# A change to a kernel

A Trainium2 kernel in raw Bass for eight cores. Each change is traced through the code before it is run; then its result is given, and at the end why.

## The inputs

From the reference program:

~~~python
D_MODEL = 1024
BATCH = 16
SEQ = 256
DEPTH = 1
DEC_BATCH = 8
DEC_SEQ = 1024
GRID_W = 64
CHUNK = 128
N_DIR = 2
H_RET = 4
DK_RET = 128
DV_RET = 256
H_M = 4
DH_M = 128
CONV_W = 3
D_FF = 2816
ROPE_BASE = 10000.0
EPS = 1e-6
GN_EPS = 1e-5
RET_QK = H_RET * DK_RET
RET_V = H_RET * DV_RET
M_W = H_M * DH_M
D_IN = 2 * RET_QK + 2 * RET_V + 4 * M_W + 2 * N_DIR * H_M + N_DIR * D_MODEL
def setup_inputs(seed: int = 0) -> dict:
    key = jax.random.key(seed)
    ks = iter(jax.random.split(key, 40))
    f32 = jnp.float32
    def nrm(shape, scale):
        return scale * jax.random.normal(next(ks), shape, f32)
    gam = 1.0 - 2.0 ** (-5.0 - jnp.arange(H_RET, dtype=f32))
    ret_logit0 = jnp.log(gam) - jnp.log1p(-gam)
    fb = jnp.linspace(3.0, 6.0, H_M, dtype=f32)
    fbias0 = jnp.concatenate([fb, fb])
    return {
        'x_prompt': nrm((BATCH, SEQ, D_MODEL), 1.0),
        'x_sample': nrm((DEC_BATCH, DEC_SEQ, D_MODEL), 1.0),
        'c': nrm((DEC_BATCH, D_MODEL), 1.0),
        'state_ret': nrm((DEC_BATCH, DEPTH, N_DIR, H_RET, DK_RET, DV_RET), 0.3),
        'state_mlstm_C': nrm((DEC_BATCH, DEPTH, N_DIR, H_M, DH_M, DH_M), 0.3),
        'state_mlstm_n': nrm((DEC_BATCH, DEPTH, N_DIR, H_M, DH_M), 0.3),
        'state_mlstm_m': nrm((DEC_BATCH, DEPTH, N_DIR, H_M), 0.5),
        'c_ctx': nrm((D_MODEL,), 1.0),
        'w_ada': nrm((DEPTH, D_MODEL, 9 * D_MODEL), D_MODEL ** -0.5),
        'b_ada': nrm((DEPTH, 9 * D_MODEL), 0.02),
        'norm_ffn1': 1.0 + nrm((DEPTH, D_MODEL), 0.02),
        'w1_ffn1': nrm((DEPTH, D_MODEL, D_FF), D_MODEL ** -0.5),
        'w3_ffn1': nrm((DEPTH, D_MODEL, D_FF), D_MODEL ** -0.5),
        'w2_ffn1': nrm((DEPTH, D_FF, D_MODEL), D_FF ** -0.5),
        'norm_mix': 1.0 + nrm((DEPTH, D_MODEL), 0.02),
        'w_in': nrm((DEPTH, D_MODEL, D_IN), D_MODEL ** -0.5),
        'conv_w': nrm((DEPTH, CONV_W, 2 * M_W), CONV_W ** -0.5),
        'conv_b': nrm((DEPTH, 2 * M_W), 0.02),
        'ret_decay_logit': ret_logit0[None, None, :] + nrm((DEPTH, N_DIR, H_RET), 0.01),
        'b_igate': nrm((DEPTH, N_DIR * H_M), 0.1),
        'b_fgate': fbias0[None, :] + nrm((DEPTH, N_DIR * H_M), 0.1),
        'ret_gn': 1.0 + nrm((DEPTH, RET_V), 0.02),
        'm_gn': 1.0 + nrm((DEPTH, M_W), 0.02),
        'w_ret_up': nrm((DEPTH, RET_V, D_MODEL), RET_V ** -0.5),
        'w_m_up': nrm((DEPTH, M_W, D_MODEL), M_W ** -0.5),
        'w_out': nrm((DEPTH, D_MODEL, D_MODEL), D_MODEL ** -0.5),
        'norm_ffn2': 1.0 + nrm((DEPTH, D_MODEL), 0.02),
        'w1_ffn2': nrm((DEPTH, D_MODEL, D_FF), D_MODEL ** -0.5),
        'w3_ffn2': nrm((DEPTH, D_MODEL, D_FF), D_MODEL ** -0.5),
        'w2_ffn2': nrm((DEPTH, D_FF, D_MODEL), D_FF ** -0.5),
        'norm_final': 1.0 + nrm((D_MODEL,), 0.02),
    }
~~~

## The kernel

This version passes the check below. Parts that the changes do not touch are left out, as marked.

~~~python
import numpy as np
from contextlib import ExitStack
import concourse.bass as bass
import concourse.mybir as mybir
from concourse.bass_utils import run_bass_kernel_spmd
F32 = mybir.dt.float32
BF16 = mybir.dt.bfloat16
AF = mybir.ActivationFunctionType
ALU = mybir.AluOpType
AX = mybir.AxisListType
D = 1024
DFF = 2816
T = 1536
NT = 12
# ... lines 15 to 28 left out
class Sig:
# ... lines 30 to 40 left out
    def after(self, key):
        return self.sem, self.value[key]
    def end(self):
        return self.sem, len(self.order) * self.step
# ... lines 45 to 48 left out
def build_program():
# ... lines 50 to 75 left out
    with ExitStack() as es:
# ... lines 77 to 89 left out
        mhalf = sb("mhalf", [128, NT], F32)
# ... lines 91 to 126 left out
        with ExitStack() as ph:
            qktok = sb("r_qktok", [128, NT, 2, 128], BF16, ph)
# ... lines 129 to 131 left out
        with ExitStack() as ph:
            wloc = sb("m_wloc", [128, NT, 8], F32, ph)
            rch = sb("m_rch", [128, NT, 8], F32, ph)
            flr = sb("m_flr", [128, NT, 8], F32, ph)
# ... lines 136 to 138 left out
            kmtok = sb("m_kmtok", [128, NT, 128], BF16, ph)
            with ExitStack() as gp:
                ig = sb("m_ig", [128, NT, 8], F32, gp)
                lf = sb("m_lf", [128, NT, 8], F32, gp)
                btok = sb("m_btok", [128, NT, 8], F32, gp)
                tot = sb("m_tot", [128, NT, 8], F32, gp)
                atok = sb("m_atok", [128, NT, 8], F32, gp)
                amax = sb("m_amax", [128, NT, 8], F32, gp)
                mprev = sb("m_mprev", [128, NT, 8], F32, gp)
                Mch = sb("m_Mch", [128, NT, 8], F32, gp)
                amaxc = sb("m_amaxc", [128, 1], F32, gp)
                diagA = sb("m_diagA", [128, 96], F32, gp)
            wv = sb("m_wv", [128, NT, 2, 130], BF16, ph)
            mos = sb("m_mos", [128, NT, 128], F32, ph)
            with ExitStack() as pr:
                rv = sb("r_rv", [128, NT, 256], BF16, pr)
# ... lines 155 to 166 left out
                rbn = sb("r_bn", [128, NT, 6], F32, pr)
                rmv = sb("r_mv", [128, NT, 2], F32, pr)
                rrs = sb("r_rs", [128, NT], F32, pr)
                rnm = sb("r_nm", [128, NT], F32, pr)
                rbS = sb("r_rbS", [128, 8, 256], BF16, pr)
            with ExitStack() as pm:
# ... lines 173 to 175 left out
                hac = sb("m_hac", [128, NT, 128], F32, pm)
# ... lines 177 to 180 left out
                mbn = sb("m_bn", [128, NT, 6], F32, pm)
                mmv = sb("m_mv", [128, NT, 2], F32, pm)
                mrs = sb("m_rs", [128, NT], F32, pm)
                mnm = sb("m_nm", [128, NT], F32, pm)
                hbf = sb("m_hbf", [128, NT, 128], BF16, pm)
        rt = [y[:].rearrange("p (t a f) -> p t a f", t=2, a=4) for y in ycv[0:2]]
        def rgs_of(h, ts):
            first = ts.start if isinstance(ts, slice) else ts
            if first < 8:
                return rgs[h % 2][:, ts, :]
            place = rgs[2] if h % 2 == 1 else kmtok[:, 0:8, :].rearrange("p (a b) n -> p a (b n)", a=4)
            return place[:, slice(ts.start - 8, ts.stop - 8), :] if isinstance(ts, slice) else place[:, ts - 8, :]
        def rv_of(h, t):
            if h % 2 == 1 or t >= 8:
                return rv[:, t, :]
            return ycv[2 + t // 4][:].bitcast(BF16)[:, t % 4 * 256:(t % 4 + 1) * 256]
        def rb_of(q, j=None):
            r = rbS[:, 4 * q:4 * q + 4, :] if q < 2 else rbP
            return r if j is None else r[:, j, :]
        def qm_of(h, a, b):
            return qmT2[:, a:b] if h % 2 == 1 and b <= 1024 else qmT[:, a:b]
# ... lines 202 to 208 stand in the diff
            merged = sb("merged", [128, 8, T], BF16, ph)
            norm_mem(2, ph)
        s0t, s1t = ycv[0:2], ycv[2:4]
        mx.close()
        xflat = xT[:].rearrange("p g a t -> p (g a t)")
        oall = xflat[:, 0:3072].rearrange("p (t n) -> p t n", t=NT)
        Sbf = xflat[:, 3072:5120].bitcast(BF16).rearrange("p (v d n) -> p v d n", v=8, d=2)
        Spb = xflat[:, 5120:5632].bitcast(BF16).rearrange("p (q d n) -> p q d n", q=2, d=2)
        Sst = [xflat[:, 5632 + i * 512:6144 + i * 512].rearrange("p (d n) -> p d n", d=2) for i in range(2)]
        Spr = [xflat[:, 6656 + i * 512:7168 + i * 512].rearrange("p (d n) -> p d n", d=2) for i in range(2)]
        kw = xflat[:, 7680:9216].bitcast(BF16).rearrange("p (t d n) -> p t d n", t=NT, d=2)
        rbP = xflat[:, 11520:12032].bitcast(BF16).rearrange("p (t n) -> p t n", t=4)
        qfb = xflat[:, 9216:10752].bitcast(BF16).rearrange("p (d t) -> p d t", d=2)
# ... lines 222 to 228 stand in the diff
            hT[2] = [sb("hT2_%d" % f, [128, T], BF16, ph) for f in range(22)]
        def f2(a):
            return a[:].rearrange("p t c -> p (t c)")
        def sig(name, events, step=1):
            return Sig(nc, es, name, events, step)
        G3 = range(3)
        H4 = range(4)
        UNITS = [(i, g, q) for g in G3 for i in range(4) for q in range(2)] + [(i, g, q) for i in range(4, 11) for g in G3 for q in range(2)]
        UNIT_NO = {u: k for k, u in enumerate(UNITS)}
# ... lines 238 to 241 left out
        FILLS = (FFN_FILLS[0] + [(k, h) for h in H4 for k in ('rA', 'rB')]
# ... lines 243 to 280 left out
        d_xr = sig("d_xr", ['x'], 16)
# ... lines 282 to 286 left out
        O_NO = {k: i for i, k in enumerate(O_ALL)}
        HQ = [(h, q) for h in H4 for q in range(3)]
        BHQ = [(b, h, q) for b in 'rm' for h, q in HQ]
        SCAN = [(b, h, i) for b in 'rm' for h in H4 for i in range(11)]
        SCAN_NO = {k: i for i, k in enumerate(SCAN)}
        T_ORDER = []
        for h in H4:
            old = [('r', h - 1, q) for q in G3] if h > 0 else []
# ... lines 295 to 303 stand in the diff
        sc_ps = sig("sc_ps", BHQ)
        stm_ready = sig("stm_ready", BHQ)
        kv_ps = sig("kv_ps", SCAN)
        s_new = sig("s_new", [k for k in SCAN if k[2] < 7 or k[2] > 8])
        p_first = sig("p_first", [k for k in SCAN if k[2] in (7, 8)])
        o_ps = sig("o_ps", O_ALL)
        o_ready = sig("o_ready", O_ALL)
        HP6 = [(h, p) for h in H4 for p in range(6)]
        HT = [(h, t) for h in H4 for t in range(NT)]
# ... lines 313 to 355 left out
        HPAIR = [(h, j) for h in H4 for j in range(6)]
# ... lines 357 to 363 left out
        h_gate = sig("h_gate", HPAIR)
# ... lines 365 to 383 left out
        def gate_mixer(e):
            e.wait_ge(*y_ps[0].end())
            e.wait_ge(*ada_ps.end())
            e.wait_ge(*mod_ready.end())
            e.wait_ge(*u_ready[1].end())
        def gate_mscan(e):
            e.wait_ge(*r_ready.end())
            e.wait_ge(*t_done.after(('r', 3, 2)))
        def gate_merge(e):
            e.wait_ge(*t_done.end())
            e.wait_ge(*osc_out[0].end())
            e.wait_ge(*osc_out[1].end())
            e.wait_ge(*osm_out.end())
# ... lines 397 to 480 left out
        def pe_ret_vg(e, h, t):
# ... lines 482 to 486 left out
            elif h > 0:
                e.wait_ge(*rgs_ready.after((h - 1, NT - 2 + t)))
# ... lines 489 to 491 left out
        def pe_t_bank(e, key):
            if T_NO[key] > 0:
                e.wait_ge(*t_done.after(T_ORDER[T_NO[key] - 1]))
# ... lines 495 to 507 left out
        def pe_ret_sc(e, h, q):
            pe_sc_bank(e, 'r', h, q)
            e.wait_ge(*t_done.after(('qk', h, q)))
            for j in range(4):
                ts = t_slice(4 * q + j)
                ins = e.matmul(out=P[4][:, j * 128:(j + 1) * 128], lhsT=qkT[:, 1, ts], rhs=qkT[:, 0, ts], start=True, stop=True)
            ins.then_inc(*sc_ps.at(('r', h, q)))
        def pe_kv_bank(e, key):
            k = SCAN_NO[key]
            if k > 0:
                old = SCAN[k - 1]
                e.wait_ge(*(p_first if old[2] in (7, 8) else s_new).after(old))
# ... lines 520 to 561 left out
        def pe_gates_lin(e):
            e.wait_ge(*d_mG.after('w'))
            for t in range(NT):
# ... lines 565 to 646 left out
        def pe_m_x(e, h, c, w):
            v = slot(('mQ', h))[:, 0:2048].rearrange("p (k n) -> p k n", k=8)
            k = X_NO[(h, c, w)]
            if c == 0 and w == 0:
                e.wait_ge(*filled(('mQ', h)))
            if k >= 2:
                e.wait_ge(*x_free.after(X_ORDER[k - 2]))
            else:
                e.wait_ge(*(qkc_ready.after((3, 5)) if k == 0 else rgs_ready.after((3, 10))))
            o0, o1, i0, i1 = WIN[w]
            for kc in range(8):
                ins = e.matmul(out=P[k % 2][:, 0:i1 - i0], lhsT=v[:, kc, c * 128:(c + 1) * 128], rhs=uT[:, kc, i0:i1], start=(kc == 0), stop=(kc == 7))
            ins.then_inc(*x_ps.at((h, c, w)))
        def pe_m_vo(e, h, p):
            v = slot(('mV', h))[:, 0:2048].rearrange("p (k n) -> p k n", k=8)
            if p == 0:
                e.wait_ge(*filled(('mV', h)))
            e.wait_ge(*(wv_ready.after(HP6[HP6.index((h, p)) - 1]) if (h, p) != (0, 0) else rgs_ready.after((3, 11))))
            for j in range(2):
                for kc in range(8):
                    ins = e.matmul(out=P[2][:, j * 256:(j + 1) * 256], lhsT=uT[:, kc, t_slice(2 * p + j)], rhs=v[:, kc, :], start=(kc == 0), stop=(kc == 7))
            ins.then_inc(*vo_ps.at((h, p)))
        def pe_m_t(e, h, u):
            pe_t_bank(e, ('k', h, u))
            e.wait_ge(*msilu_ready.after((h, 1, 2 if u == 0 else 3)))
            a, b = PART[u]
            for t in range(a, b):
                ins = e.transpose(out=Pb[3][:, (t - a) * 128:(t - a + 1) * 128], in_=kmT[:, t_slice(t)], identity=identb[:])
            ins.then_inc(*t_ps.at(('k', h, u)))
        def pe_m_sc(e, h, q):
            pe_sc_bank(e, 'm', h, q)
            e.wait_ge(*msilu_ready.after((h, 1, 2 if q < 2 else 3)))
            for j in range(4):
                ts = t_slice(4 * q + j)
                ins = e.matmul(out=P[4][:, j * 128:(j + 1) * 128], lhsT=kmT[:, ts], rhs=qm_of(h, ts.start, ts.stop), start=True, stop=True)
            ins.then_inc(*sc_ps.at(('m', h, q)))
        def pe_m_cl(e, h, i):
            pe_kv_bank(e, ('m', h, i))
            if i in (0, 7):
                u = 0 if i == 0 else 1
                e.wait_ge(*t_done.after(('k', h, u)))
                e.wait_ge(*wcol.after((h, u)))
            tf, tb_ = (i, 7 - i) if i < 7 else ((8, 9), (10, 11), (9, 8), (11, 10))[i - 7]
            e.matmul(out=P[5][:, 0:130], lhsT=kmtok[:, tf, :], rhs=wv_of(h, tf, tf + 1)[:, 0, 0, :], start=True, stop=True)
            e.matmul(out=P[5][:, 130:260], lhsT=kmtok[:, tb_, :], rhs=wv_of(h, tb_, tb_ + 1)[:, 0, 1, :], start=True, stop=True).then_inc(*kv_ps.at(('m', h, i)))
# ... lines 692 to 708 left out
                    ins = e.matmul(out=o[:, d * 130:(d + 1) * 130], lhsT=qm_of(h, n * 128, n * 128 + 128), rhs=cross[d], start=False, stop=True)
            ins.then_inc(*o_ps.at(key))
        def pe_m_hm(e, h, u):
            pe_t_bank(e, ('hm', h, u))
            a, b = PART[u]
            e.wait_ge(*m_norm.after((h, b - 1)))
            for t in range(a, b):
                ins = e.transpose(out=Pb[3][:, (t - a) * 128:(t - a + 1) * 128], in_=hbf[:, t, :], identity=identb[:])
# ... lines 717 to 740 stand in the diff
                pe_m_cl(e, h, 9)
                pe_m_nd(e, h, 8)
                pe_m_nd(e, h, 9)
            elif at == 9:
                pe_m_cl(e, h, 10)
                pe_m_nd(e, h, 10)
                pe_m_nd(e, h, 11)
        def pe_m_a(e, h):
            at = 0
            for c in range(2):
                for w in range(3):
                    pe_m_x(e, h, c, w)
                    pe_ret_rest(e, 3, at) if h == 0 else pe_m_rest(e, h - 1, at)
                    at += 1
                    if 3 * c + w < 4:
                        pe_m_vo(e, h, 3 * c + w)
                        pe_ret_rest(e, 3, at) if h == 0 else pe_m_rest(e, h - 1, at)
                        at += 1
            if h == 0:
                for at in (11, 12, 13):
                    pe_ret_rest(e, 3, at)
        def pe_m_b(e, h):
            pe_m_x(e, h, 0, 3)
# ... lines 764 to 781 stand in the diff
                    pe_merge_gate(e, (at - 1) // 4, (at - 1) // 2 % 2)
                pe_m_rest(e, 3, at)
            pe_m_hm(e, 3, 0)
            pe_m_hm(e, 3, 1)
        def pe_merge_gate(e, k, i):
            dc, g = DG[k]
            rg = slot(('up', dc))
            e.wait_ge(*filled(('up', dc)))
# ... lines 790 to 942 left out
        def dve_decay(e):
# ... lines 944 to 963 left out
            e.wait_ge(*dec_act.end())
# ... lines 965 to 1048 left out
        def dve_ret_rest(e, h, at):
# ... lines 1050 to 1079 left out
        def dve_ret_a(e, h):
            dve_rope(e, h, 0)
            if h > 0:
                dve_ret_rest(e, h - 1, 0)
                dve_ret_rest(e, h - 1, 1)
# ... lines 1085 to 1087 left out
            if h > 0:
                for at in (2, 3, 4):
                    dve_ret_rest(e, h - 1, at)
# ... lines 1091 to 1093 left out
            if h > 0:
                for at in (5, 6, 7):
                    dve_ret_rest(e, h - 1, at)
# ... lines 1097 to 1100 left out
            if h > 0:
                dve_ret_rest(e, h - 1, 8)
            else:
                dve_gates_chain(e)
        def dve_ret_b(e, h):
# ... lines 1106 to 1108 left out
            if h > 0:
                dve_ret_rest(e, h - 1, 9)
# ... lines 1111 to 1115 left out
        def dve_gates_first(e):
            G3_ = P[4][:, 0:192].rearrange("p (t c) -> p t c", c=16)
            e.wait_ge(*g_pe.after('lin'))
            e.tensor_tensor(out=ig[:], in0=G3_[:, :, 0:8], in1=sm('bi').unsqueeze(1).to_broadcast([128, NT, 8]), op=ALU.add).then_inc(*g_dve.at('ig'))
            e.tensor_tensor(out=lf[:], in0=G3_[:, :, 8:16], in1=sm('bf').unsqueeze(1).to_broadcast([128, NT, 8]), op=ALU.add).then_inc(*g_dve.at('lfb'))
# ... lines 1121 to 1131 left out
        def dve_gates_chain(e):
# ... lines 1133 to 1143 left out
            for c in CHAIN:
                kind, d, i = c
                cs = slice(4 * d, 4 * d + 4)
                if kind == 's':
                    t = i if d == 0 else 7 - i
                    ts, nx = slice(t, t + 1), (slice(t + 1, t + 2) if d == 0 else slice(t - 1, t))
                    if i > 0:
                        e.wait_ge(*g_dve.after((('s', d, i - 1), 'next')))
                else:
                    ts = slice(8 + (i + d) % 2, 12, 2)
# ... lines 1154 to 1156 left out
                e.tensor_tensor(out=Mch[:, ts, cs], in0=amax[:, ts, cs], in1=mprev[:, ts, cs], op=ALU.max).then_inc(*g_dve.at((c, 'M')))
                e.wait_ge(*g_dve.after((c, 'M')))
                if kind == 'p' and i == 1:
                    e.tensor_tensor(out=mfin[:, :, cs], in0=tot[:, ts, cs], in1=Mch[:, ts, cs], op=ALU.add).then_inc(*g_dve.at((c, 'next')))
                elif not (kind == 's' and i == 7):
                    e.tensor_tensor(out=mprev[:, nx, cs], in0=tot[:, ts, cs], in1=Mch[:, ts, cs], op=ALU.add).then_inc(*g_dve.at((c, 'next')))
# ... lines 1163 to 1170 left out
        def dve_m_conv(e, h, c, w):
# ... lines 1172 to 1195 left out
        def dve_m_wv(e, h, p):
            e.wait_ge(*mos_ready.after((h, p)))
            if h > (1 if p < 4 else 0):
                e.wait_ge(*o_ps.after(('m', h - 2, 0) if p < 4 else ('m', h - 1, 11)))
            elif h == 0:
                e.wait_ge(*g_act.end())
            t = 2 * p
            vin = P[2][:].rearrange("p (t n) -> p t n", t=2)[:, :, 0:128]
            e.tensor_tensor(out=wv_of(h, t, t + 2)[:, :, :, 0:128], in0=vin.unsqueeze(2).to_broadcast([128, 2, 2, 128]),
                            in1=wloc[:, t:t + 2, h::4].unsqueeze(3).to_broadcast([128, 2, 2, 128]), op=ALU.mult).then_inc(*wv_ready.at((h, p)))
        def dve_m_wcol(e, h, u):
            a, b = PART[u]
            if h > (1 if u == 0 else 0):
                e.wait_ge(*o_ps.after(('m', h - 2, 0) if u == 0 else ('m', h - 1, 11)))
            e.tensor_copy(out=wv_of(h, a, b)[:, :, :, 128], in_=wloc[:, a:b, h::4]).then_inc(*wcol.at((h, u)))
# ... lines 1211 to 1221 left out
        def dve_m_s(e, h, i):
            e.wait_ge(*kv_ps.after(('m', h, i)))
            if i < 7:
                if i == 0:
                    e.wait_ge(*c_loaded.after(h))
                    if h > 0:
                        e.wait_ge(*cbf_ready.after((h - 1, 7)))
                else:
                    e.wait_ge(*cbf_ready.after((h, i - 1)))
                    e.wait_ge(*s_new.after(('m', h, i - 1)))
                src, dst = Cst[i % 2], Cst[(i + 1) % 2]
                tt = (i, 7 - i)
            else:
                src = dst = Cpr[i - 9]
                e.wait_ge(*p_first.after(('m', h, i - 2)))
                tt = ((9, 8), (11, 10))[i - 9]
            for d in range(2):
                dh = 4 * d + h
                ins = e.scalar_tensor_tensor(out=dst[:, d, :], in0=src[:, d, :], scalar=rch[:, tt[d], dh:dh + 1], in1=P[5][:, d * 130:(d + 1) * 130],
                                             op0=ALU.mult, op1=ALU.add)
            ins.then_inc(*s_new.at(('m', h, i)))
        def dve_m_den(e, h, j):
            a, b = PAIRS[j]
            ts = slice(a, b + 1, b - a)
            k = HPAIR.index((h, j))
            e.wait_ge(*o_ready.after(('m', h, O_ORDER[2 * j + 1])))
            if k >= 2:
                e.wait_ge(*h1_ready.after(HPAIR[k - 2]))
                e.wait_ge(*h_sum.after(HPAIR[k - 2]))
            den = nd[k % 2][:].rearrange("p s (d n) -> p s d n", d=2)[:, :, :, 128]
            e.scalar_tensor_tensor(out=rec[k % 2][:], in0=den, scalar=-1.0, in1=den, op0=ALU.mult, op1=ALU.max).then_inc(*den_abs.at((h, j)))
            e.wait_ge(*den_abs.after((h, j)))
            e.tensor_tensor(out=rec[k % 2][:], in0=rec[k % 2][:], in1=flr[:, ts, h::4], op=ALU.max).then_inc(*den_ready.at((h, j)))
            e.wait_ge(*den_ready.after((h, j)))
            e.reciprocal(out=rec[k % 2][:], in_=rec[k % 2][:]).then_inc(*rec_ready.at((h, j)))
        def dve_m_h(e, h, j):
            a, b = PAIRS[j]
            ts = slice(a, b + 1, b - a)
# ... lines 1260 to 1266 left out
            e.scalar_tensor_tensor(out=hac[:, ts, :], in0=mos_of(h, ts), scalar=1.0, in1=hac[:, ts, :], op0=ALU.add, op1=ALU.mult).then_inc(*h_gate.at((h, j)))
            e.wait_ge(*h_gate.after((h, j)))
# ... lines 1269 to 1274 left out
            for t in (a, b):
                ins = e.bn_aggr(out=mmv[:, t, :], in_=mbn[:, t, :])
            ins.then_inc(*m_agg.at((h, j)))
        def dve_m_nm(e, h, u):
            a, b = PART[u]
            e.wait_ge(*m_rstd.after((h, u)))
            if h > 0:
                e.wait_ge(*m_norm.after((h - 1, b - 1)))
# ... lines 1283 to 1386 stand in the diff
                s = k % 2
                e.wait_ge(*sig_ready.after((dc, g, 0)))
                e.wait_ge(*mg_ps.after((dc, g, 0)))
                e.tensor_tensor(out=s0t[s][:], in0=s0t[s][:], in1=P[mg_bank(k, 0)][:], op=ALU.mult).then_inc(*mg_ready.at((dc, g, 0)))
                e.wait_ge(*sig_ready.after((dc, g, 1)))
                e.wait_ge(*mg_ps.after((dc, g, 1)))
                e.tensor_tensor(out=s1t[s][:], in0=s1t[s][:], in1=P[mg_bank(k, 1)][:], op=ALU.mult).then_inc(*mg_ready.at((dc, g, 1)))
                e.wait_ge(*mg_ready.after((dc, g, 1)))
# ... lines 1395 to 1408 left out
        def gate_ffn2_h(e):
            e.wait_ge(*wo_ps.end())
# ... lines 1411 to 1471 left out
        def act_ffn(e, n):
            for k, u in enumerate(UNITS):
# ... lines 1474 to 1484 left out
                elif n == 2:
                    e.wait_ge(*wo_ps.end())
                e.activation(out=sa[n][k % 2][:], in_=P[2 * (k % 2)][:], func=AF.Silu).then_inc(*silu_ready[n].at(u))
            for k, (dc, g) in enumerate(YUNITS):
                if dc < 4:
                    continue
                if dc == 4:
                    if n == 0 and g == 0:
                        e.wait_ge(*ada_ps.end())
# ... lines 1494 to 1570 left out
        def act_ret_r(e, h, q):
            e.wait_ge(*t_ps.after(('r', h, q)))
            for c in range(2):
                ins = e.activation(out=rT[:, 2 * h + c, q * 512:(q + 1) * 512], in_=Pb[3][:, c * 512:(c + 1) * 512], func=AF.Identity,
                                   scale=sm('retgn', 2 * h + c, 2 * h + c + 1))
            ins.then_inc(*t_done.at(('r', h, q)))
        def act_ret_rest(e, h, at):
# ... lines 1578 to 1610 left out
        def act_ret_a(e, h):
            for t in range(8):
                act_ret_vg(e, h, t)
                if h > 0:
                    if t == 0 and h > 1:
                        act_ret_r(e, h - 2, 2)
                    for at in {0: (0,), 1: (1, 2), 2: (3,), 3: (4, 5), 4: (6,), 5: (7,), 6: (8,)}.get(t, ()):
                        act_ret_rest(e, h - 1, at)
# ... lines 1619 to 1624 left out
        def act_ret_b(e, h):
            if h > 0:
                act_ret_r(e, h - 1, 0)
# ... lines 1628 to 1635 left out
            if h > 0:
                act_ret_r(e, h - 1, 1)
            act_ret_sbf(e, h, 2)
            act_ret_vg(e, h, 10)
            if h > 0:
                act_ret_rest(e, h - 1, 9)
# ... lines 1642 to 1657 left out
        def act_m_mid(e, h, c, w):
            k = X_NO[(h, c, w)]
            ch = c * 4 + h
            o0, o1, i0, i1 = WIN[w]
            e.wait_ge(*x_ps.after((h, c, w)))
            if k >= 4:
                e.wait_ge(*msilu_ready.after(X_ORDER[k - 4]))
            e.activation(out=ycv[k % 4][:, 0:o1 - o0], in_=P[k % 2][:, o0 - i0:o1 - i0], func=AF.Identity, bias=sm('conv', ch * 4 + 3, ch * 4 + 4),
                         scale=sm('conv', ch * 4 + 1, ch * 4 + 2)).then_inc(*x_mid.at((h, c, w)))
        def act_m_silu(e, h, c, w):
            k = X_NO[(h, c, w)]
            o0, o1, i0, i1 = WIN[w]
            e.wait_ge(*x_free.after((h, c, w)))
            if h > 0:
                if c == 0 and (w == 3 or h > 1):
                    e.wait_ge(*o_ps.after(('m', h - 1, 11) if w == 3 else ('m', h - 2, 0)))
                if c == 1:
                    e.wait_ge(*t_ps.after(('k', h - 1, 0 if w < 3 else 1)))
                    e.wait_ge(*sc_ps.after(('m', h - 1, 1 if w < 3 else 2)))
# ... lines 1677 to 1686 stand in the diff
                         scale=0.5).then_inc(*mos_ready.at((h, p)))
        def act_m_t(e, h, u):
            a, b = PART[u]
            e.wait_ge(*t_ps.after(('k', h, u)))
            if h > 0:
                e.wait_ge(*kv_ps.after(('m', h - 1, 6 if u == 0 else 10)))
            e.activation(out=kmtok[:, a:b, :].rearrange("p t n -> p (t n)"), in_=Pb[3][:, 0:(b - a) * 128], func=AF.Copy).then_inc(*t_done.at(('k', h, u)))
        def act_m_cbf(e, h, v):
            if v == 0:
                e.wait_ge(*c_loaded.after(h))
                e.wait_ge(*c_zero.after('c'))
                if h > 0:
                    e.wait_ge(*o_ps.after(('m', h - 1, 0)))
            else:
                e.wait_ge(*s_new.after(('m', h, v - 1)))
            for d in range(2):
                t = v if d == 0 else 7 - v
                ins = e.activation(out=Cbf[:, v, d, :], in_=Cst[v % 2][:, d, :], func=AF.Identity, scale=rch[:, t, 4 * d + h:4 * d + h + 1])
            ins.then_inc(*cbf_ready.at((h, v)))
        def act_m_first(e, h, q):
            e.wait_ge(*kv_ps.after(('m', h, 7 + q)))
            if h > 0:
                e.wait_ge(*osc_out[q].after(h - 1))
                if q == 0:
                    e.wait_ge(*o_ps.after(('m', h - 1, 11)))
            e.activation(out=Cpr[q][:].rearrange("p d n -> p (d n)"), in_=P[5][:, 0:260], func=AF.Copy)
            for d in range(2):
                t = 8 + 2 * q + 1 - d
                ins = e.activation(out=Cpb[:, q, d, :], in_=P[5][:, d * 130:(d + 1) * 130], func=AF.Identity, scale=rch[:, t, 4 * d + h:4 * d + h + 1])
            ins.then_inc(*p_first.at(('m', h, 7 + q)))
# ... lines 1717 to 1732 left out
        def act_m_norm(e, h, t):
            e.wait_ge(*m_nm.after((h, t // 8)))
            if h > 0 and t in (0, 8):
                e.wait_ge(*t_ps.after(('hm', h - 1, t // 8)))
            e.activation(out=hbf[:, t, :], in_=hac[:, t, :], func=AF.Identity, bias=mnm[:, t:t + 1], scale=mrs[:, t:t + 1]).then_inc(*m_norm.at((h, t)))
        def act_m_hm(e, h, u):
            a, b = PART[u]
            e.wait_ge(*t_ps.after(('hm', h, u)))
            if h == 0 and u == 0:
                e.wait_ge(*qfb_ready.end())
                e.wait_ge(*sc_ps.after(('r', 3, 2)))
# ... lines 1744 to 1868 stand in the diff
            e.wait_ge(*mg_ps.after((dc, g, 2 + i)))
            if k >= 2:
                e.wait_ge(*mg_ready.after(DG[k - 2] + (2,)))
            else:
                e.wait_ge(*msilu_ready.end())
            e.activation(out=dst[:], in_=P[mg_bank(k, 2 + i)][:], func=AF.Sigmoid).then_inc(*sig_ready.at((dc, g, i)))
        def act_merge(e):
            for k in range(2, 24):
                act_merge_gate(e, k, 0)
                act_merge_gate(e, k, 1)
        def act_w_out(e):
            for g, dc in GD:
                if dc == 3 and g > 0:
                    act_rstd(e, 2, g - 1)
                if g == 0 and dc == 0:
                    e.wait_ge(*mg_ready.end())
# ... lines 1885 to 1914 left out
        def pool_ada(e, blk):
# ... lines 1916 to 1918 left out
            if blk == 4:
                e.wait_ge(*u_ready[0].end())
# ... lines 1921 to 1923 left out
        def ring_free(e, key):
# ... lines 1925 to 1927 left out
            old = FILLS[no - 4]
            if old[0] == 'w13':
                e.wait_ge(*up_ps[old[1]].after(((old[2], 2, 1), 1)))
            elif old[0] == 'w2':
                e.wait_ge(*y_ps[old[1]].after((old[2], 2)))
            elif old[0] == 'rA':
                e.wait_ge(*qk_ps.after((old[1], 5)))
            elif old[0] == 'rB':
                e.wait_ge(*vg_ps.after((old[1], NT - 1)))
            elif old[0] == 'mQ':
                e.wait_ge(*x_ps.after((old[1], 1, 3)))
            elif old[0] == 'mV':
                e.wait_ge(*vo_ps.after((old[1], 5)))
            elif old[0] == 'up':
                e.wait_ge(*mg_ps.after((old[1], 2, 1)))
            else:
                e.wait_ge(*wo_ps.after((2, old[1] * 4 + 3)))
# ... lines 1945 to 1956 left out
        def pool_ret_gate(e, h, q):
            ts = slice(4 * q, 4 * q + 4)
# ... lines 1959 to 1962 left out
            e.tensor_tensor(out=rb_of(q), in0=oall[:, ts, :], in1=rgs_of(h, ts), op=ALU.mult).then_inc(*r_ready.at((h, q)))
# ... lines 1964 to 2028 left out
        def sp_program(e):
# ... lines 2030 to 2039 left out
            for h in H4:
# ... lines 2041 to 2046 left out
                if h == 1:
                    e.wait_ge(*g_dve.end())
                    e.dma_start(out=osm_d, in_=mfin[0:1].rearrange("p a b -> p (a b)")).then_inc(*osm_out.at('osm'))
            sp_ret_out(e, 3)
            gate_mscan(e)
            for h in H4:
                if h > 0:
                    e.wait_ge(*cbf_ready.after((h - 1, 6)))
                    e.wait_ge(*s_new.after(('m', h - 1, 6)))
                e.dma_start(out=Cst[0][:, :, 0:129], in_=smc_d.rearrange("p (d h) v -> p h d v", d=2)[:, h]).then_inc(*c_loaded.at(h))
                if h > 0:
                    sp_m_out(e, h - 1)
            e.wait_ge(*o_ps.after(('m', 3, 0)))
            e.wait_ge(*h_gate.after((3, 3)))
            e.wait_ge(*osr_out[0].end())
            e.wait_ge(*osr_out[1].end())
            e.dma_start(out=xT[:], in_=xs_d).then_inc(*d_xr.at('x'))
            sp_m_out(e, 3)
            for g in G3:
                for half in range(2):
                    e.wait_ge(*tm_ready[3].after((g, 4 * half + 3)))
                    e.dma_start(out=y_d[:, g, 4 * half:4 * half + 4], in_=xT[:, g, 4 * half:4 * half + 4]).then_inc(*y_out.at((g, half)))
            e.wait_ge(*y_out.end())
            e.wait_ge(*osr_out[0].end())
            e.wait_ge(*osr_out[1].end())
            e.wait_ge(*osc_out[0].end())
            e.wait_ge(*osc_out[1].end())
            e.wait_ge(*osm_out.end())
# ... lines 2075 to 2176 left out
~~~

## The check

Each version is built for the chip and then run in the instruction-level simulator with its race detector on. The run must end, and the outputs must be finite and agree with the reference within bounds. A version can fail by a data race, a semaphore race, a deadlock, NaN or inf, wrong values, a read of memory that it has not written, or a refusal by the build. The simulator fills memory that was never written with NaN and refuses most reads of bytes that still belong to an earlier tile. The race detector takes semaphore waits and drains, with what follows from them, as order. Queue order serves between TensorE's matmuls and transposes, except in the row-tile case below; on another engine it does not order a compute instruction's write after an earlier compute instruction's read, whatever the distance. It also counts as data races, when nothing orders them, two engines on one PSUM bank and 32-partition quadrant, reads included; two matmuls from different row tiles of one tiling mode into one bank and quadrant; and two Pool instructions in which different Q7 cores both read or both write the same 16 partitions, the cores being counted from each operand's start partition. A wait on an engine's compute instruction covers its earlier compute instructions. Most reads of SBUF or PSUM bytes last written under another tensor's name are refused, padding included.

## Change 1, to the kernel above

~~~diff
--- before.py
+++ after.py
@@ -202,7 +202,7 @@
         def wv_of(h, a, b):
             return wv2[:, a:b] if h % 2 == 1 and b <= 8 else wv[:, a:b]
         def mos_of(h, ts):
-            return mos2[:, ts] if h % 2 == 1 and ts.stop <= 8 else mos[:, ts]
+            return mos2[:, ts] if h % 2 == 1 else mos[:, ts]
         iota_row = consts2[:, 0:128]
         diffm = consts2[:, 128:256]
         with ExitStack() as ph:
@@ -222,7 +222,7 @@
         sTm = xflat[:, 10752:11520].bitcast(BF16)
         qmT2 = xflat[:, 0:512].bitcast(BF16)
         wv2 = xflat[:, 3072:4112].bitcast(BF16).rearrange("p (t d n) -> p t d n", t=8, d=2)
-        mos2 = xflat[:, 4112:5136].rearrange("p (t n) -> p t n", t=8)
+        mos2 = xflat[:, 4112:5648].rearrange("p (t n) -> p t n", t=NT)
         with ExitStack() as ph:
             norm_mem(3, ph)
             sa[2] = [sb("sa2_%d" % i, [128, 512], F32, ph) for i in range(2)]
@@ -295,9 +295,8 @@
             T_ORDER += old[0:1] + [('qk', h, 0), ('qk', h, 1)] + old[1:2] + [('qk', h, 2)] + old[2:3]
         T_ORDER += [('r', 3, q) for q in G3]
         for h in H4:
-            old = [('hm', h - 1, u) for u in range(2)] if h > 0 else []
-            T_ORDER += [('k', h, 0)] + old[0:1] + [('k', h, 1)] + old[1:2]
-        T_ORDER += [('hm', 3, 0), ('hm', 3, 1)]
+            T_ORDER += [('hm', h - 2, u) for u in range(2) if h > 1] + [('k', h, 0), ('k', h, 1)]
+        T_ORDER += [('hm', h, u) for h in (2, 3) for u in range(2)]
         T_NO = {k: i for i, k in enumerate(T_ORDER)}
         t_ps = sig("t_ps", T_ORDER)
         t_done = sig("t_done", T_ORDER)
@@ -717,24 +716,30 @@
             ins.then_inc(*t_ps.at(('hm', h, u)))
         def pe_m_rest(e, h, at):
             if at == 0:
+                pe_m_cl(e, h, 3)
+            elif at == 1:
                 pe_m_cl(e, h, 4)
-            elif at == 1:
                 pe_m_nd(e, h, 3)
                 pe_m_nd(e, h, 4)
+            elif at == 2:
                 pe_m_cl(e, h, 5)
-            elif at == 2:
                 pe_m_nd(e, h, 5)
                 pe_m_nd(e, h, 2)
             elif at == 3:
                 pe_m_cl(e, h, 6)
+                if h > 0:
+                    pe_m_hm(e, h - 1, 0)
+            elif at == 4:
                 pe_m_nd(e, h, 6)
                 pe_m_nd(e, h, 1)
             elif at == 5:
+                pe_m_cl(e, h, 7)
                 pe_m_nd(e, h, 7)
                 pe_m_nd(e, h, 0)
             elif at == 6:
                 pe_m_sc(e, h, 2)
-                pe_m_cl(e, h, 7)
+                if h > 0:
+                    pe_m_hm(e, h - 1, 1)
             elif at == 7:
                 pe_m_cl(e, h, 8)
             elif at == 8:
@@ -764,18 +769,13 @@
             pe_m_vo(e, h, 4)
             pe_m_t(e, h, 0)
             pe_m_sc(e, h, 0)
+            pe_m_x(e, h, 1, 3)
             pe_m_cl(e, h, 0)
-            pe_m_x(e, h, 1, 3)
             pe_m_sc(e, h, 1)
+            pe_m_vo(e, h, 5)
             pe_m_cl(e, h, 1)
-            pe_m_vo(e, h, 5)
+            pe_m_t(e, h, 1)
             pe_m_cl(e, h, 2)
-            if h > 0:
-                pe_m_hm(e, h - 1, 0)
-            pe_m_t(e, h, 1)
-            pe_m_cl(e, h, 3)
-            if h > 0:
-                pe_m_hm(e, h - 1, 1)
         def pe_m_c(e):
             for at in range(10):
                 if at in (1, 3, 5, 7):
@@ -1283,104 +1283,109 @@
             e.scalar_tensor_tensor(out=mnm[:, a:b], in0=mmv[:, a:b, 0], scalar=-1.0, in1=mrs[:, a:b], op0=ALU.mult, op1=ALU.mult).then_inc(*m_nm.at((h, u)))
         def dve_m_rest(e, h, at):
             if at == 0:
+                dve_m_s(e, h, 3)
+            elif at == 1:
                 dve_m_s(e, h, 4)
-            elif at == 1:
-                dve_m_s(e, h, 5)
                 dve_m_den(e, h, 0)
             elif at == 2:
+                dve_m_s(e, h, 5)
+            elif at == 3:
+                dve_m_h(e, h, 0)
+                dve_m_den(e, h, 1)
                 dve_m_s(e, h, 6)
-                dve_m_h(e, h, 0)
-            elif at == 3:
-                dve_m_den(e, h, 1)
             elif at == 4:
                 dve_m_h(e, h, 1)
+            elif at == 5:
                 dve_m_den(e, h, 2)
-            elif at == 5:
+            elif at == 6:
                 dve_m_h(e, h, 2)
                 dve_m_mask(e, h, 2)
                 dve_m_den(e, h, 3)
-            elif at == 6:
+            elif at == 7:
                 dve_m_h(e, h, 3)
-            elif at == 7:
+            elif at == 8:
                 dve_m_s(e, h, 9)
-            elif at == 8:
+            elif at == 9:
                 dve_m_s(e, h, 10)
                 dve_m_den(e, h, 4)
                 dve_m_nm(e, h, 0)
                 dve_m_den(e, h, 5)
+            elif at == 10:
                 dve_m_h(e, h, 4)
+            elif at == 11:
                 dve_m_h(e, h, 5)
             else:
                 dve_m_nm(e, h, 1)
         def dve_m_a(e, h):
+            if h == 0:
+                dve_m_a0(e)
+                return
             dve_m_conv(e, h, 0, 0)
-            if h > 0:
-                dve_m_rest(e, h - 1, 0)
-            else:
-                dve_ret_rest(e, 3, 0)
+            dve_m_rest(e, h - 1, 0)
             dve_m_wv(e, h, 0)
-            if h > 0:
-                dve_m_rest(e, h - 1, 1)
-            else:
-                dve_ret_rest(e, 3, 1)
+            dve_m_rest(e, h - 1, 1)
             dve_m_conv(e, h, 0, 1)
-            if h > 0:
-                dve_m_rest(e, h - 1, 2)
-            else:
-                dve_ret_rest(e, 3, 2)
+            dve_m_rest(e, h - 1, 2)
             dve_m_wv(e, h, 1)
-            if h > 0:
-                dve_m_rest(e, h - 1, 3)
-            else:
-                dve_ret_rest(e, 3, 3)
+            dve_m_rest(e, h - 1, 3)
             dve_m_conv(e, h, 0, 2)
-            if h > 0:
-                dve_m_rest(e, h - 1, 4)
-            else:
-                dve_ret_rest(e, 3, 4)
+            dve_m_rest(e, h - 1, 4)
             dve_m_wv(e, h, 2)
-            if h == 0:
-                dve_ret_rest(e, 3, 5)
+            dve_m_rest(e, h - 1, 5)
             dve_m_conv(e, h, 1, 0)
-            if h > 0:
-                dve_m_rest(e, h - 1, 5)
+            dve_m_rest(e, h - 1, 6)
             dve_m_wv(e, h, 3)
-            if h > 0:
-                dve_m_rest(e, h - 1, 6)
-            else:
-                dve_ret_rest(e, 3, 6)
+            dve_m_rest(e, h - 1, 7)
             dve_m_conv(e, h, 1, 1)
-            if h > 0:
-                dve_m_rest(e, h - 1, 7)
-            else:
-                dve_ret_rest(e, 3, 7)
+            dve_m_rest(e, h - 1, 8)
             dve_m_conv(e, h, 1, 2)
             dve_m_wcol(e, h, 0)
-            if h > 0:
-                dve_m_rest(e, h - 1, 8)
-            else:
-                dve_ret_rest(e, 3, 8)
-                dve_ret_rest(e, 3, 9)
+            dve_m_rest(e, h - 1, 9)
+        def dve_m_a0(e):
+            dve_m_conv(e, 0, 0, 0)
+            dve_ret_rest(e, 3, 0)
+            dve_m_wv(e, 0, 0)
+            dve_ret_rest(e, 3, 1)
+            dve_m_conv(e, 0, 0, 1)
+            dve_ret_rest(e, 3, 2)
+            dve_m_wv(e, 0, 1)
+            dve_ret_rest(e, 3, 3)
+            dve_m_conv(e, 0, 0, 2)
+            dve_ret_rest(e, 3, 4)
+            dve_m_wv(e, 0, 2)
+            dve_ret_rest(e, 3, 5)
+            dve_m_conv(e, 0, 1, 0)
+            dve_m_wv(e, 0, 3)
+            dve_ret_rest(e, 3, 6)
+            dve_m_conv(e, 0, 1, 1)
+            dve_ret_rest(e, 3, 7)
+            dve_m_conv(e, 0, 1, 2)
+            dve_m_wcol(e, 0, 0)
+            dve_ret_rest(e, 3, 8)
+            dve_ret_rest(e, 3, 9)
         def dve_m_b(e, h):
             dve_m_conv(e, h, 0, 3)
             if h == 0:
                 gate_mscan(e)
                 e.memset(Cst[0][:, :, 129:130], 0.0).then_inc(*c_zero.at('c'))
                 e.memset(wv2[:, :, :, 128:130], 0.0).then_inc(*c_zero.at('w'))
+            else:
+                dve_m_rest(e, h - 1, 10)
             dve_m_mask(e, h, 0)
+            if h > 0:
+                dve_m_rest(e, h - 1, 11)
+            dve_m_s(e, h, 0)
             dve_m_wv(e, h, 4)
-            dve_m_s(e, h, 0)
             dve_m_mask(e, h, 1)
+            dve_m_conv(e, h, 1, 3)
             dve_m_s(e, h, 1)
-            dve_m_conv(e, h, 1, 3)
             dve_m_wv(e, h, 5)
+            dve_m_wcol(e, h, 1)
             dve_m_s(e, h, 2)
-            dve_m_wcol(e, h, 1)
-            if h > 0:
-                dve_m_rest(e, h - 1, 9)
-            dve_m_s(e, h, 3)
+            if h > 0:
+                dve_m_rest(e, h - 1, 12)
         def dve_m_c(e):
-            for at in range(10):
+            for at in range(13):
                 dve_m_rest(e, 3, at)
         def dve_merge(e):
             for k, (dc, g) in enumerate(DG):
@@ -1677,10 +1682,8 @@
             e.activation(out=qm_of(h, o0, o1) if c == 0 else kmT[:, o0:o1], in_=ycv[k % 4][:, 0:o1 - o0], func=AF.Silu).then_inc(*msilu_ready.at((h, c, w)))
         def act_m_mos(e, h, p):
             e.wait_ge(*vo_ps.after((h, p)))
-            if h > 1 and p == 0:
-                e.wait_ge(*h_gate.after((h - 2, 3)))
-            elif h > 0 and p == 4:
-                e.wait_ge(*h_gate.after((h - 1, 5)))
+            if h > 1 and p in (0, 4):
+                e.wait_ge(*h_gate.after((h - 2, 3 if p == 0 else 5)))
             elif h == 0 and p == 0:
                 e.wait_ge(*g_dve.end())
             e.activation(out=mos_of(h, slice(2 * p, 2 * p + 2)), in_=P[2][:].rearrange("p (t n) -> p t n", t=2)[:, :, 128:256], func=AF.Tanh,
@@ -1744,125 +1747,141 @@
             e.activation(out=hmT[:, h, a * 128:b * 128], in_=Pb[3][:, 0:(b - a) * 128], func=AF.Identity, scale=sm('mgn', h, h + 1)).then_inc(*t_done.at(('hm', h, u)))
         def act_m_rest(e, h, at):
             if at == 0:
+                act_m_cbf(e, h, 4)
+            elif at == 1:
                 act_m_cbf(e, h, 5)
                 act_m_nd(e, h, 3)
                 act_m_nd(e, h, 4)
-            elif at == 1:
+            elif at == 2:
                 act_m_cbf(e, h, 6)
-            elif at == 2:
+            elif at == 3:
                 act_m_nd(e, h, 5)
                 act_m_nd(e, h, 2)
+            elif at == 4:
                 act_m_h1(e, h, 0)
-            elif at == 3:
+                if h > 0:
+                    act_m_hm(e, h - 1, 0)
+            elif at == 5:
                 act_m_cbf(e, h, 7)
                 act_m_nd(e, h, 6)
                 act_m_nd(e, h, 1)
+            elif at == 6:
                 act_m_h1(e, h, 1)
-            elif at == 4:
+            elif at == 7:
+                act_m_first(e, h, 0)
                 act_m_nd(e, h, 7)
                 act_m_nd(e, h, 0)
+            elif at == 8:
                 act_m_h1(e, h, 2)
-            elif at == 5:
-                act_m_first(e, h, 0)
+            elif at == 9:
+                act_m_first(e, h, 1)
+                if h > 0:
+                    act_m_hm(e, h - 1, 1)
+            elif at == 10:
                 act_m_h1(e, h, 3)
-            elif at == 6:
-                act_m_first(e, h, 1)
-            elif at == 7:
+            elif at == 11:
                 act_m_nd(e, h, 8)
                 act_m_nd(e, h, 9)
-            elif at == 8:
+            elif at == 12:
                 act_m_nd(e, h, 10)
                 act_m_nd(e, h, 11)
                 act_m_h1(e, h, 4)
-            elif at == 9:
                 act_m_h1(e, h, 5)
-            elif at in (10, 11):
-                for t in range(4 * at - 40, 4 * at - 36):
+            else:
+                for t in range(4 * at - 52, 4 * at - 48):
                     act_m_norm(e, h, t)
-            elif at == 12:
-                act_m_hm(e, h, 0)
-            elif at == 13:
-                for t in range(8, 12):
-                    act_m_norm(e, h, t)
-            else:
-                act_m_hm(e, h, 1)
-        def act_rest(e, h, at):
-            if h > 0:
-                act_m_rest(e, h - 1, at)
-            else:
-                act_ret_rest(e, 3, at)
         def act_m_a(e, h):
+            if h == 0:
+                act_m_a0(e)
+                return
             act_m_mid(e, h, 0, 0)
-            if h == 0:
-                act_ret_r(e, 2, 2)
-            elif h > 1:
-                act_m_rest(e, h - 2, 14)
+            act_m_rest(e, h - 1, 0)
             act_m_mos(e, h, 0)
-            act_rest(e, h, 0)
+            act_m_rest(e, h - 1, 1)
             act_m_silu(e, h, 0, 0)
             act_m_mid(e, h, 0, 1)
-            act_rest(e, h, 1)
+            act_m_rest(e, h - 1, 2)
             act_m_mos(e, h, 1)
-            act_rest(e, h, 2)
+            act_m_rest(e, h - 1, 3)
             act_m_silu(e, h, 0, 1)
+            act_m_rest(e, h - 1, 4)
             act_m_mid(e, h, 0, 2)
-            act_rest(e, h, 3)
+            act_m_rest(e, h - 1, 5)
             act_m_mos(e, h, 2)
             act_m_silu(e, h, 0, 2)
-            if h == 0:
-                act_rest(e, h, 4)
-                act_m_mid(e, h, 1, 0)
-                act_rest(e, h, 5)
-            else:
-                act_m_mid(e, h, 1, 0)
-                act_rest(e, h, 4)
+            act_m_rest(e, h - 1, 6)
+            act_m_rest(e, h - 1, 7)
+            act_m_mid(e, h, 1, 0)
+            act_m_rest(e, h - 1, 8)
             act_m_mos(e, h, 3)
             act_m_silu(e, h, 1, 0)
-            act_rest(e, h, 6 if h == 0 else 5)
+            act_m_rest(e, h - 1, 9)
             act_m_mid(e, h, 1, 1)
-            act_rest(e, h, 7 if h == 0 else 6)
+            act_m_rest(e, h - 1, 10)
             act_m_silu(e, h, 1, 1)
             act_m_mid(e, h, 1, 2)
-            if h > 0:
-                act_rest(e, h, 7)
+            act_m_rest(e, h - 1, 11)
             act_m_silu(e, h, 1, 2)
-            act_rest(e, h, 8)
-            if h == 0:
-                act_ret_r(e, 3, 0)
-                act_ret_r(e, 3, 1)
-                act_ret_rest(e, 3, 9)
-                act_ret_r(e, 3, 2)
-            else:
-                act_rest(e, h, 9)
+            act_m_rest(e, h - 1, 12)
+        def act_m_a0(e):
+            act_m_mid(e, 0, 0, 0)
+            act_ret_r(e, 2, 2)
+            act_m_mos(e, 0, 0)
+            act_ret_rest(e, 3, 0)
+            act_m_silu(e, 0, 0, 0)
+            act_m_mid(e, 0, 0, 1)
+            act_ret_rest(e, 3, 1)
+            act_m_mos(e, 0, 1)
+            act_ret_rest(e, 3, 2)
+            act_m_silu(e, 0, 0, 1)
+            act_m_mid(e, 0, 0, 2)
+            act_ret_rest(e, 3, 3)
+            act_m_mos(e, 0, 2)
+            act_m_silu(e, 0, 0, 2)
+            act_ret_rest(e, 3, 4)
+            act_m_mid(e, 0, 1, 0)
+            act_ret_rest(e, 3, 5)
+            act_m_mos(e, 0, 3)
+            act_m_silu(e, 0, 1, 0)
+            act_ret_rest(e, 3, 6)
+            act_m_mid(e, 0, 1, 1)
+            act_ret_rest(e, 3, 7)
+            act_m_silu(e, 0, 1, 1)
+            act_m_mid(e, 0, 1, 2)
+            act_m_silu(e, 0, 1, 2)
+            act_ret_rest(e, 3, 8)
+            act_ret_r(e, 3, 0)
+            act_ret_r(e, 3, 1)
+            act_ret_rest(e, 3, 9)
+            act_ret_r(e, 3, 2)
         def act_m_b(e, h):
             act_m_mid(e, h, 0, 3)
             if h == 0:
                 gate_mscan(e)
             act_m_cbf(e, h, 0)
+            act_m_t(e, h, 0)
             act_m_mos(e, h, 4)
+            if h > 0:
+                act_m_rest(e, h - 1, 13)
             act_m_silu(e, h, 0, 3)
-            act_m_t(e, h, 0)
+            act_m_mid(e, h, 1, 3)
             act_m_cbf(e, h, 1)
-            act_m_mid(e, h, 1, 3)
-            if h > 0:
-                act_rest(e, h, 10)
+            act_m_silu(e, h, 1, 3)
+            if h > 0:
+                act_m_rest(e, h - 1, 14)
+            act_m_mos(e, h, 5)
             act_m_cbf(e, h, 2)
-            act_m_mos(e, h, 5)
-            act_m_silu(e, h, 1, 3)
-            if h > 0:
-                act_rest(e, h, 11)
-                act_rest(e, h, 12)
+            act_m_t(e, h, 1)
+            if h > 0:
+                act_m_rest(e, h - 1, 15)
             act_m_cbf(e, h, 3)
-            act_m_t(e, h, 1)
-            if h > 0:
-                act_rest(e, h, 13)
-            act_m_cbf(e, h, 4)
         def act_m_c(e):
-            act_m_rest(e, 2, 14)
-            for at in range(15):
+            for at in range(16):
                 act_m_rest(e, 3, at)
-                if at in (1, 2, 4, 5):
-                    act_merge_gate(e, *{1: (0, 0), 2: (0, 1), 4: (1, 0), 5: (1, 1)}[at])
+                if at in (1, 3, 5, 7):
+                    act_merge_gate(e, (at - 1) // 4, (at - 1) // 2 % 2)
+            act_m_hm(e, 3, 0)
+            act_m_hm(e, 3, 1)
         def act_merge_gate(e, k, i):
             dc, g = DG[k]
             dst = (s0t, s1t)[i][k % 2]
~~~

### Trace

1. Hunks in the diff's order.
 - `mos_of`: odd heads use `mos2` for all twelve tiles; before, only where `ts.stop <= 8`.
 - `mos2`: `xflat` columns 4112 to 5648, was 4112 to 5136; 8 tiles become `NT`.
 - `T_ORDER`: the `hm` transposes move two heads behind (PSUM bank 3, `t_ps`, `t_done`).
 - `pe_m_rest` and `pe_m_b`: `cl` 3 and 7 and `hm` move; x, vo and t are reordered (banks 0 to 5).
 - `dve_m_rest`, `dve_m_a`, `dve_m_a0`, `dve_m_b`, `dve_m_c`: state updates, denominators and gates are redistributed over 13 slots.
 - `act_m_mos`: the reuse wait becomes `h_gate.after((h - 2, 3 if p == 0 else 5))` for `h > 1`, at p 0 and 4.
 - `act_m_rest`, `act_m_a`, `act_m_a0`, `act_m_b`, `act_m_c`: 16 slots, `hm` one head later.
 - `sp_program` is printed and not in the diff.

2. The new `mos2` region. The extra columns 5136 to 5648 are tiles 8 to 11. They lie over `Spb` (5120 to 5632) and over the first 16 columns of `Sst[0]` (5632 to 6144). Could the first write meet live retention data? That write is `act_m_mos(e, 1, p)` with p 4 and 5, on the Scalar engine. It comes after `act_m_b(e, 0)`, which runs `gate_mscan`: `r_ready.end()` and `t_done.after(('r', 3, 2))`. Every retention gate has finished by then, so the retention outputs that read the states have been made. Size also fits: 1536 columns are 12 by 128 fp32, inside `xT`. This side closes at `gate_mscan`.

3. Reuse of `mos` and `mos2` between heads. Head 2 writes `mos` after head 0, head 3 writes `mos2` after head 1.
 - p = 0 of head 3 waits for `h_gate` (1, 3), the last of tiles 0 to 7.
 - p = 4 waits for `h_gate` (1, 5), the last of tiles 8 to 11.
 - Head 1 needs no wait against head 0, because it uses the other buffer for all tiles.
 The gate reads `mos_of(h, ts)` in `dve_m_h` and signals `h_gate`, so the readers are covered. This closes.

4. Who else writes `xflat`? It is `xT` flattened, and the end of `sp_program` has `e.dma_start(out=xT[:], in_=xs_d).then_inc(*d_xr.at('x'))`, a write of every column, 4112 to 5648 included. Its waits are:
 `e.wait_ge(*o_ps.after(('m', 3, 0)))`
 `e.wait_ge(*h_gate.after((3, 3)))`
 and the two `osr_out` ends, which concern retention outputs.
 Head 3 is odd, so `mos_of(3, ts)` is now `mos2` for every pair. Do all its readers stand behind `h_gate` (3, 3)?
 - The pairs follow the output order 3,4 then 5,2 then 6,1 then 7,0 then 8,9 then 10,11.
 - Pair 3 is tiles 0 and 7, `slice(0, 8, 7)`; it ends the sample tiles.
 - Pair 4 is `slice(8, 10, 1)` and reads columns 5136 to 5392. Pair 5 is `slice(10, 12, 1)` and reads 5392 to 5648.
 Both are read by `e.scalar_tensor_tensor(out=hac[:, ts, :], in0=mos_of(h, ts), ...)`, which signals `h_gate` (3, 4) and (3, 5). Before the change those tiles lived in `mos`, outside `xT`, and the wait on (3, 3) was enough.

5. Does some other wait hold the reload back until pair 5? The `o_ps` wait is for tile 0, the eighth output; tiles 8 to 11 are issued later, in `pe_m_rest` at 8 and 9. On the Vector engine pair 3 is gated in `dve_m_rest` at 7, pairs 4 and 5 only at 10 and 11, with `dve_m_s` 9 and 10, `den` 4 and 5 and `nm` between. The SP queue's earlier items are `c_loaded` for head 3 and `sp_m_out(e, 2)`, which concern head 2 and the start of head 3. `sp_m_out(e, 3)` comes after the reload. So the sequencer may issue it as soon as (3, 3) has been signalled, while pairs 4 and 5 are still to be read. In the opposite direction, `dve_m_h` for pair 4 would need a wait on `d_xr` for an order; its left-out lines could hold one, but such a wait would only put the overwrite first and give residual data as the gate. Either way the reload does not come after the reads. By the Trainium skill's DMA page, the order a kernel author has for a DMA is the semaphore wait before its issue; no such wait covers these reads.

6. Order of the T bank. The new order is k0, k1 for heads 0 and 1, then hm 0, k 2, hm 1, k 3, hm 2, hm 3. TensorE calls `pe_m_hm(e, h - 1, ...)` inside `pe_m_rest(e, h, 3)` and `(e, h, 6)`. `pe_m_a(e, 2)` runs rest of head 1, hence hm 0, before `pe_m_t(e, 2, 0)`; `pe_m_a(e, 3)` gives hm 1; `pe_m_c` gives hm 2, then hm 3. Scalar does the same at 4 and 9. The counters agree.

7. Could a deadlock come first? The chain for a middle head is walked.
 - TensorE: x00, r0, vo0, r1, x01, r2, vo1, r3, x02, r4, vo2, r5, x10, r6, vo3, r7, x11, r8, x12, r9.
 - r0 issues `cl` 3 after state 2 from `dve_m_b`; Vector r0 updates state 3; Scalar r0 makes `cbf` 4, needed by outputs 3 and 4 in TensorE r1.
 - `cbf` 5 is at Scalar r1, for outputs 5 and 2; `cbf` 6 at r2, for 6 and 1; `cbf` 7 at r5, for 7 and 0 in TensorE r5. Scalar r5 needs state 6, Vector r3, which needs `cl` 6 of TensorE r3 and `h1` 0 of Scalar r4. Each is earlier on its queue.
 - `cl` 7 in TensorE r5 feeds `first` 0 at Scalar r7; `cl` 8 in r7 follows it; `first` 1 at Scalar r9 frees the bank for `cl` 9 in r8.
 - Vector r7 waits for `h1` 3 at Scalar r10, which follows mid11, whose matmul follows TensorE r7; none needs Vector r8.
 - Vector r9 `den` 5 needs outputs 10 and 11, taken by Scalar r12 ahead of its `h1` 4 and 5.
 No cycle shows in printed lines. Where `m_rstd` is made is left out.

8. Other buffers. `kmT` is overwritten by `silu` only behind `sc_ps` of the head before, and TensorE issues `sc` 2 in r6, ahead of x of window 3. `hbf` is rewritten behind `t_ps` of `hm` one head earlier, issued in the preceding `pe_m_a`, or for head 3 in `pe_m_c`. `qmT2` and `wv2` in `xflat` serve only tiles below 8, so `o_ps` (3, 0) still covers them for the reload. Only `mos2` outgrew the wait.

9. Weighing. The scheduling changes appear consistent. The reload of `xT` is unordered with the Vector reads of `mos2` tiles 8 to 11 of head 3; it is a property of the waits, present on every schedule, and the detector should report it, ahead of any comparison of values. Forecast: a data race between `d_xr` and the gates of pairs 4 and 5 in head 3.

Verdict before the run: it fails with a data race (chance of passing: 4 in 100).

### Result

The version failed with a data race.

~~~text
RaceCondition: Single-core race (core 0)
READ(sb_xT) without proper synchronization with prior op WRITE(sb_xT) that updates d_xr to 16, but this READ only waited on d_xr >= 0. The prior op is SDMA packets on HWDGE queue of SP (qSPDynamicHW) engines 0,1,2,3,4,5,6,7,8,9,10,11,12,13,14,15 (#30 on engine 0).
Prior Instruction I-14018 :  SP DMACopy out=[dt.float32@sb_xT_set:[[12288, 128], [1, 12288]]] in=[dt.float32@x_spill_set:[[12288, 128], [1, 12288]]] queue=qSPDynamicHW mode=Copy oob_is_err=True cce_op=AluOpType.bypass single_packet=False ant_dge_precooked=True  update:S[d_xr]+=16
Current Instruction I-10602 : DVE TensorScalarPtr out=[dt.float32@sb_m_hac_set+1024:[[1536, 128], [1, 256]]] in=[dt.float32@sb_xT_set+5136:[[12288, 128], [1, 256]], 1, dt.float32@sb_m_hac_set+1024:[[1536, 128], [1, 256]]] op0=AluOpType.add reverse0=False op1=AluOpType.mult reverse1=False apply_transpose=False is_tensor_scalar_addr=False is_scalar_tensor_tensor=True is_tensor_tensor_scan=False negate_second_output=False  update:S[h_gate]++1
~~~

## Trying a fix

Steps 4 and 5 found it: I-14018 is the `d_xr` reload, I-10602 the head 3 pair 4 gate, reading `sb_xT` from column 5136 with `d_xr >= 0`. The reload must wait for pair 5, `h_gate` (3, 5), the last `mos2` reader; delaying readers would expose overwritten gates.

~~~diff
--- before.py
+++ after.py
@@ -2077,5 +2077,5 @@
                     sp_m_out(e, h - 1)
             e.wait_ge(*o_ps.after(('m', 3, 0)))
-            e.wait_ge(*h_gate.after((3, 3)))
+            e.wait_ge(*h_gate.after((3, 5)))
             e.wait_ge(*osr_out[0].end())
             e.wait_ge(*osr_out[1].end())
~~~

`h_gate` (3, 5) is the last event and covers pair 4 as well, so every `mos2` read precedes the reload. The new risk is a cycle: `dve_m_c` must reach slot 11 without `d_xr` or `sp_m_out(e, 3)`. No printed line needs either there, and `gate_merge` already waits for the later `hm` transposes. No space changes. A second fault in the new slot order may still be hidden, but most of the schedule had run. Chance of passing: 90 in 100.

The patched version passed the check.

The pass confirms that waiting for `h_gate` (3, 5) orders the reload behind both pairs and that no cycle or second fault remains for the checker; the patched version was not run on a chip. The patch cures the fault with no more order than the last reader needs. It gives up the overlap of the reload with the gates of pairs 4 and 5. No run tested the slot hunks alone.

## Why change 1 failed

The deciding rule comes from the code's waits and the Trainium skill's DMA page: semaphore waits happen on the issuing sequencer, so once its listed waits pass, the copy may start. Before the change, tiles 8 to 11 of every head stayed in `mos`, outside `xT`, so the wait for tiles 0 to 7 sufficed. A chip could have the data its gates read overwritten with reloaded x.

The trace in hindsight. The forecast was right. Steps 4 and 5 decided it, and the column that step 4 computed for pair 4 is the one in the message. As step 9 says, the missing order is on every schedule, though the overwrite itself depends on timing. Step 2's claim about the last readers of `Spb` and `Sst[0]` rests on left-out retention lines, as the absence of a cycle in step 7 rests on where `m_rstd` is made. Step 5 left open a wait on `d_xr` in the gate's hidden lines; the message settles it with `only waited on d_xr >= 0`. The pass of the patched version, with one wait changed, settles for the checker what steps 2 and 7 rest on left-out lines, and bears out steps 3, 6 and 8.

To carry over. When a buffer grows inside a region that a later DMA reloads whole, recheck that the DMA's wait covers the last reader of the added columns.
